# A change to a kernel

A Trainium2 kernel in Tile. Each change is traced through the code before it is run; then its result is given, and at the end why.

## The inputs

From the reference program:

~~~python
D_MODEL = 1024
BATCH = 1
SEQ = 256
DEPTH = 2
DEC_BATCH = 8
DEC_SEQ = 4
PAST_LEN = 256
PAGE_SIZE = 128
N_BRANCH = 4
POOL_GROUPS = 4
POOL_GROUP_W = 64
POOL_W = POOL_GROUPS * POOL_GROUP_W
POOL_WINDOWS = (2, 4, 8, 16)
POOL_STATE = 15
CONF_W = 256
CONF_K = 31
SCONV_W = 256
SCONV_K = 3
N_HEADS = 8
HEAD_DIM = 64
ATT_W = N_HEADS * HEAD_DIM
IDX_HEADS = 4
IDX_DIM = 64
TOPK_MAX = 256
Q_BLOCK = 128
ROPE_THETA = 10000.0
PE_DIM = 256
D_FF = ((8 * D_MODEL + 3 * 256 - 1) // (3 * 256)) * 256
ALPHA = (2 * DEPTH) ** 0.25
BETA = (8 * DEPTH) ** -0.25
LN_EPS = 1e-5
IN_SPLITS = (N_BRANCH * D_MODEL, POOL_W, 2 * CONF_W, 3 * SCONV_W, ATT_W, ATT_W, ATT_W,
             IDX_HEADS * IDX_DIM, IDX_DIM, IDX_HEADS)
IN_COLS = sum(IN_SPLITS)
kernel_name = 'hybrid_pool_conformer_shortconv_dsa_step'
~~~

The reference program's inputs, by name, type and shape:

~~~text
x_prompt: float32 [1, 256, 1024]
x_sample: float32 [8, 4, 1024]
cache_k: float32 [2, 20, 128, 8, 64]
cache_v: float32 [2, 20, 128, 8, 64]
cache_kidx: float32 [2, 20, 128, 64]
state_pool: float32 [2, 8, 15, 256]
state_conv: float32 [2, 8, 30, 256]
state_sconv: float32 [2, 8, 2, 256]
page_table: int32 [8, 2]
p_prompt: float32 [2, 1, 256, 256]
p_sample: float32 [2, 8, 4, 256]
w_in: float32 [2, 1024, 7492]
pool_mix: float32 [2, 4, 64, 64]
pool_scale: float32 [2, 256]
conv_w: float32 [2, 31, 256]
conv_b: float32 [2, 256]
conv_ln_g: float32 [2, 256]
conv_ln_b: float32 [2, 256]
sconv_w: float32 [2, 3, 256]
w_br_pool: float32 [2, 256, 1024]
w_br_conv: float32 [2, 256, 1024]
w_br_sconv: float32 [2, 256, 1024]
w_br_attn: float32 [2, 512, 1024]
w_o: float32 [2, 1024, 1024]
ln1_g: float32 [2, 1024]
ln1_b: float32 [2, 1024]
w_ffn_in: float32 [2, 1024, 5632]
w_ffn_out: float32 [2, 2816, 1024]
w_pe: float32 [2, 256, 1024]
w_pg: float32 [2, 1024, 1024]
ln2_g: float32 [2, 1024]
ln2_b: float32 [2, 1024]
~~~

## The kernel

This version passes the check below. Parts that the changes do not touch are left out, as marked.

~~~python
import math
from contextlib import ExitStack
import numpy as np
import concourse.bass as bass
import concourse.tile as tile
from concourse import mybir
from concourse.bass import ds
F32 = mybir.dt.float32
F32R = mybir.dt.float32r
I32 = mybir.dt.int32
AF = mybir.ActivationFunctionType
OP = mybir.AluOpType
AX = mybir.AxisListType
L = 2
D = 1024
KD = 8
TP = 256
NB = 8
TS = 4
NS = NB * TS
N = TP + NS
H = 8
DH = 64
FF = 2816
KF = FF // 128
PHYS = 20
PG = 128
ALPHA = (2 * L) ** 0.25
EPS = 1e-5
TOP_P = 64
TOP_S = 65
NEG = -3.0e38
MARK = -3.3e38
BIG = -(2.0 ** 100)
NK = TP + TS
KP = PG + TS // 2
G = 8
C_GATE, C_POOL, C_CONF, C_SC, C_Q, C_K, C_V, C_QI, C_KI = 0, 4096, 4352, 4864, 5632, 6144, 6656, 7168, 7424
CE = 30 + TP + NB * 34
PE_ = 15 + TP + NB * 19
SE = 2 + TP + NB * 6
NTILES = L * (27 * 8 + 32 * 8 + 80 + 64 + 44 * 8 + 176 + 16 + 64)
NGROUPS = NTILES // G
def constants():
# ... lines 45 to 47 left out
    pos = np.concatenate([np.arange(TP), np.tile(TP + np.arange(TS), NB)]).astype(np.float32)
    ang = (pos[:, None] * inv[None, :]).astype(np.float32)
    cos, sin = np.cos(ang).T, np.sin(ang).T
    c["cos"] = np.tile(cos, (4, 1))
    c["sin"] = np.tile(np.concatenate([-sin, sin]), (2, 1))
# ... lines 53 to 85 left out
CONST, COFF, SELH = constants()
PAR = {"pool_scale": (0, 2), "conv_b": (2, 2), "cg": (4, 2), "cb": (6, 2), "g1": (8, 8), "b1": (16, 8),
       "g2": (24, 8), "b2": (32, 8), "conv_w": (40, 62), "sconv_w": (102, 6), "mix": (108, 256)}
NPAR = 364
LAG = 3
NWARM = 3
VECTOR, BOTH = (0,), (0, 1)
class Task:
    def __init__(self, gen, low):
        self.gen, self.wake, self.done, self.low, self.needs = gen, 0, False, low, BOTH
class Builder:
    AHEAD_DMA, AHEAD_HI, AHEAD_LO = 5, 3, 2
    NAX, NB_, NS_ = 4, 14, 9
    def __init__(self, tc, ctx, d):
        self.tc, self.nc, self.d = tc, tc.nc, d
        p = lambda name, **k: ctx.enter_context(tc.tile_pool(name=name, **k))
# ... lines 102 to 113 left out
        self.ax_freed = []
        self.hold = False
    def mm(self):
        return self.ps.tile([128, 512], F32, name="mm", tag="mm", bufs=4)
    def ax(self):
        return self.ps.tile([128, 512], F32, name="ax", tag="ax", bufs=self.NAX)
    def s(self, dt=F32, n=N):
        return self.sb.tile([128, n], dt, name="s", tag="s", bufs=self.NS_)
    def b(self, shape, dt=F32):
        self.b_live += 1
        assert self.b_live <= self.NB_, "no slot"
        return self.sb.tile(shape, dt, name="b", tag="b", bufs=self.NB_)
    def free(self, n=1):
        self.b_live -= n
    def get_b(self, shape, dt=F32):
        while self.b_live >= self.NB_:
            yield 1
        return self.b(shape, dt)
    def drop_ax(self, tick):
        self.ax_live -= sum(n for t, n in self.ax_freed if t <= tick)
        self.ax_freed = [f for f in self.ax_freed if f[0] > tick]
    def get_ax(self, n=1):
        self.drop_ax(self.tick)
        while self.ax_live + n > self.NAX:
            yield 1
            self.drop_ax(self.tick)
        self.ax_live += n
        t = [self.ax() for _ in range(n)]
        return t[0] if n == 1 else t
    def free_ax(self, n=1):
        self.ax_freed.append((self.tick + 1, n))
    def c(self, k):
        i, o, n = COFF[k]
        return self.cts[i][:, o:o + n]
    def par(self, k):
        o, n = PAR[k]
        return self.prm[:, o:o + n]
    def start(self, gen, low=False):
        t = Task(gen, low)
        self.tasks.append(t)
        return t
    def step(self, t):
        try:
            r = next(t.gen)
        except StopIteration:
            t.done = True
            self.tasks.remove(t)
            return
        if isinstance(r, int):
            t.wake = self.tick + r
        elif r is VECTOR or r is BOTH:
            t.needs = r
        else:
            self.left[0] -= r[0]
            self.left[1] -= r[1]
    def side(self):
        self.tick += 1
        for i in range(2):
            self.left[i] = min(self.left[i], 0.0) + self.budget[i]
        can = lambda t: not t.done and t.wake <= self.tick and all(self.left[i] > 0 for i in t.needs)
        while True:
            ready = [t for t in self.tasks if can(t)]
            if not ready:
                break
            ready = [t for t in ready if not t.low] or ready
            for t in ready:
                if can(t):
                    self.step(t)
    def cost(self, d, a):
        self.left[0] -= d
        self.left[1] -= a
    def finish(self, t):
        n = 0
        while not t.done:
            if t.wake <= self.tick:
                self.step(t)
            else:
                self.tick += 1
                for u in list(self.tasks):
                    if u is not t and u.wake <= self.tick:
                        self.step(u)
            n += 1
            assert n < 3000, "stuck"
    def fetch(self, g, only=0):
        nc = self.nc
        to = [min(g + a, NGROUPS - 1) if only in (0, i + 1) else -1
              for i, a in enumerate((self.AHEAD_DMA, self.AHEAD_HI, self.AHEAD_LO))]
        while self.ndma <= to[0]:
            for i in range(len(cut(self.ndma))):
                self.load(i)
        while self.nhi <= to[1]:
            for i in range(len(cut(self.nhi))):
                self.high(i)
        while self.nlo <= to[2]:
            for i in range(len(cut(self.nlo))):
                self.low(i)
    def load(self, i):
        g, c = self.ndma, cut(self.ndma)
        if i == 0:
            self.raw[g] = self.wp.tile([128, G * 128], F32, name="wraw", tag="wraw", bufs=4)
        self.nc.sync.dma_start(self.raw[g][:, c[i]], self.d["w"][g][:, c[i]])
        self.ndma += i == len(c) - 1
    def high(self, i):
        g, c = self.nhi, cut(self.nhi)
        if i == 0:
            self.hi[g] = self.wp.tile([128, G * 128], F32R, name="whi", tag="whi", bufs=4)
        self.nc.scalar.activation(self.hi[g][:, c[i]], self.raw[g][:, c[i]], AF.Copy)
        self.nhi += i == len(c) - 1
    def low(self, i):
        g, c = self.nlo, cut(self.nlo)
        if i == 0:
            self.lo[g] = self.wp.tile([128, G * 128], F32R, name="wlo", tag="wlo", bufs=3)
        self.nc.vector.tensor_tensor(self.lo[g][:, c[i]], self.raw[g][:, c[i]], self.hi[g][:, c[i]].bitcast(F32),
                                     op=OP.subtract)
        if i == len(c) - 1:
            self.raw.pop(g)
            self.nlo += 1
    def W(self, key):
        n = len(self.keys)
        self.keys.append(key)
        g, i = divmod(n, G)
        if i == 0:
            self.hi.pop(g - 1, None)
            self.lo.pop(g - 1, None)
            self.group = g
            self.fetch(g, 1 if self.hold else 0)
            self.side()
        return self.hi[g][:, i * 128:(i + 1) * 128], self.lo[g][:, i * 128:(i + 1) * 128]
    def mm3(self, out, key, rh, rl, first, last):
        wh, wl = self.W(key)
        m = self.nc.tensor.matmul
        m(out, wh, rh, start=first, stop=False)
        m(out, wh, rl, start=False, stop=False)
        m(out, wl, rh, start=False, stop=last)
    def proj(self, name, cols, rh, rl, nk, row0=0, bank=None):
        outs = [(bank or self.mm)() for _ in cols]
        for k in range(nk):
            for o, c in zip(outs, cols):
                self.mm3(o[:, :N], (name, self.l, row0 + k * 128, c), rh[:, k], rl[:, k], k == 0, k == nk - 1)
        return [o[:, :N] for o in outs]
    def outer(self, name, cols, rh, rl, nk):
        outs = []
        def part(k):
            if not outs:
                outs.extend((self.mm if i < 4 else self.ax)()[:, :N] for i in range(len(cols)))
            n, m = 0, self.nc.tensor.matmul
            while n < len(cols):
                now = min(room(len(self.keys)), len(cols) - n) if k < nk - 1 else 1
                early = len(self.keys) < 2 * G
                w = [(outs[i], *self.W((name, self.l, k * 128, cols[i]))) for i in range(n, n + now)]
                for o, wh, wl in w:
                    m(o, wh, rh[:, k], start=k == 0, stop=False)
                for second in ((1, 0) if early else (0, 1)):
                    for o, wh, wl in w:
                        if second:
                            m(o, wh, rl[:, k], start=False, stop=not early and k == nk - 1)
                        else:
                            m(o, wl, rh[:, k], start=False, stop=False)
                n += now
        return outs, part
    def split(self, h, l, src):
        self.nc.scalar.activation(h, src, AF.Copy)
        self.nc.vector.tensor_tensor(l, src, h.bitcast(F32), op=OP.subtract)
    def ln_part(self, k):
        nc, xf = self.nc, self.xf
        if k == 0:
            self.lnt = self.b([128, 4, N])
            self.half = self.s(F32R)
        elif k < 4:
            nc.gpsimd.tensor_tensor(self.half if k == 3 else self.lnt[:, 0], self.lnt[:, 0] if k > 1 else xf[:, 0],
                                    xf[:, k], op=OP.add)
        else:
            self.sqs.append(k)
    def ln_flush(self, n):
        for k in self.sqs[:n]:
            self.ln_square(k)
        del self.sqs[:n]
    def ln_pivot(self, scale=None):
        nc, xf = self.nc, self.xf
        p = self.ax()[:, :N]
        nc.tensor.matmul(p, self.o512, self.half, start=True, stop=True)
        for k in (4, 5, 6, 7):
            if scale:
                nc.vector.scalar_tensor_tensor(xf[:, k], xf[:, k], scale, p, op0=OP.mult, op1=OP.subtract)
            else:
                nc.vector.tensor_tensor(xf[:, k], xf[:, k], p, op=OP.subtract)
        for k in range(4):
            nc.vector.tensor_tensor(xf[:, k], xf[:, k], p, op=OP.subtract)
        self.sqs = [0, 1, 2, 3]
    def ln_square(self, k):
        nc, xf, (sd, sq) = self.nc, self.xf, (self.lnt[:, 1], self.lnt[:, 2])
        if k == 0:
            nc.scalar.activation(sq, xf[:, k], AF.Square)
        elif k < KD - 1:
            t = self.s()
            nc.scalar.activation(t, xf[:, k], AF.Square)
            nc.gpsimd.tensor_tensor(sq, sq, t, op=OP.add)
        else:
            nc.vector.tensor_tensor(self.lnt[:, 0], xf[:, k], xf[:, k], op=OP.mult)
        if k == 5:
            nc.vector.tensor_tensor(sd, xf[:, 4], xf[:, 5], op=OP.add)
        elif k == 6:
            nc.vector.tensor_tensor(sd, sd, xf[:, 6], op=OP.add)
    def ln_warm(self, f=AF.Sqrt):
        t = self.sb.tile([128, 1], F32, name="warm", tag="warm", bufs=1)
        self.nc.scalar.activation(t, self.c("eps"), f)
    def ln(self, g, b, after=None, fill={}):
        nc, xf = self.nc, self.xf
        g, b = self.par(g), self.par(b)
        q = N // 4
        st, mu = self.ax(), self.ax()[:, :N]
        m4, s4 = st[:, :q], st[:, q:2 * q]
        o = self.c("o1024")
        def quarters(out, src, first=False, last=False):
            for j in range(4):
                nc.tensor.matmul(out[32 * j:32 * j + 32], o[:, :32], src[:, q * j:q * j + q], start=first, stop=last)
        d, d2, d7, d72 = self.lnt[:, 1], self.lnt[:, 2], xf[:, KD - 1], self.lnt[:, 0]
        self.fetch(self.group, 3)
        out = {}
        if 0 in fill:
            out[0] = fill[0]()
        nc.tensor.matmul(mu, o, d, start=True, stop=False)
        quarters(m4, d, first=True)
        quarters(m4, d7)
        quarters(s4, d2)
        quarters(s4, d72, last=True)
        nc.tensor.matmul(mu, o, d7, start=False, stop=True)
        if 1 in fill:
            out[1] = fill[1]()
        t = [self.sb.tile([128, q], F32, name="q", tag="q", bufs=3) for _ in range(3)]
        nc.scalar.activation(t[0], m4, AF.Square)
        nc.vector.tensor_tensor(t[1], s4, t[0], op=OP.subtract)
        if 0 in fill:
            out[0]()
        nc.scalar.activation(t[2], t[1], AF.Sqrt, bias=self.c("eps"))
        mus = self.lnt[:, 3]
        nc.scalar.activation(mus, mu, AF.Copy)
        self.fetch(self.group - 1, 2)
        nc.vector.reciprocal(t[1], t[2])
        if 1 in fill:
            out[1]()
        rs = self.ax()[:, :N]
        for j in range(4):
            nc.tensor.matmul(rs[:, q * j:q * j + q], self.c("ident")[:, 32 * j:32 * j + 1].to_broadcast([128, 128]),
                             t[1], start=True, stop=True)
        if 2 in fill:
            out[2] = fill[2]()
        nd = 2 if after else 3
        for k in range(nd):
            nc.vector.tensor_tensor(xf[:, k], xf[:, k], mu, op=OP.subtract)
        for k in range(nd, KD):
            nc.gpsimd.tensor_tensor(xf[:, k], xf[:, k], mus, op=OP.subtract)
        ys = {}
        def first(k):
            y = ys[k] = self.s()
            nc.vector.tensor_tensor(y, xf[:, k], rs, op=OP.mult)
            if after:
                nc.scalar.activation(self.xh[:, k], y, AF.Identity, bias=b[:, k:k + 1], scale=g[:, k:k + 1])
        def second(k):
            y = ys.pop(k)
            if not after and k not in (3, 7):
                nc.scalar.activation(xf[:, k], y, AF.Identity, bias=b[:, k:k + 1], scale=g[:, k:k + 1])
            else:
                nc.vector.tensor_scalar(xf[:, k], y, g[:, k:k + 1], b[:, k:k + 1], op0=OP.mult, op1=OP.add)
            if after:
                nc.vector.tensor_tensor(self.xl[:, k], xf[:, k], self.xh[:, k].bitcast(F32), op=OP.subtract)
            elif k in (0, 1, 3, 5, 6, 7):
                c = slice(k - 1 if k in (3, 5) else k, k + 1)
                nc.sync.dma_start(self.d["y"][:, c], xf[:, c])
        first(0)
        if 2 in fill:
            out[2]()
        second(0)
        first(1)
        for k in range(2, KD + 2):
            if k < KD:
                first(k)
            if k <= KD:
                second(k - 1)
            if k == 2:
                self.hold = False
                self.fetch(self.group)
            if after:
                after(k - 2)
                if k == 7:
                    self.ln_warm(AF.Sigmoid)
        self.free()
    def rope(self, out, ps, rows):
        nc = self.nc
        sw = self.s()
        for a in range(0, rows, 64):
            nc.scalar.activation(sw[a:a + 32], ps[a + 32:a + 64], AF.Copy)
            nc.scalar.activation(sw[a + 32:a + 64], ps[a:a + 32], AF.Copy)
        nc.vector.tensor_tensor(out, ps[:rows], self.c("cos")[:rows], op=OP.mult)
        nc.gpsimd.tensor_tensor(sw[:rows], sw[:rows], self.c("sin")[:rows], op=OP.mult)
        nc.gpsimd.tensor_tensor(out, out, sw[:rows], op=OP.add)
        self.cost(1.0, 1.3)
    def qkv(self, qs):
        nc, l = self.nc, self.l
        x = (self.xh, self.xl, KD)
        qi = self.sb.tile([128, 2, N], F32, name="qi", tag="qi", bufs=1)
        ki = self.sb.tile([128, N], F32, name="ki", tag="ki", bufs=1)
        wi = self.sb.tile([4, N], F32, name="wi", tag="wi", bufs=1)
        self.q, self.k, self.v, self.qi, self.ki, self.wi = (*(self.b([128, 4, N]) for _ in range(3)), qi, ki, wi)
        q, k, v = self.q, self.k, self.v
        for i in range(2):
            self.rope(qi[:, i], qs[i], 128)
        a, = self.proj("w_in", [C_KI], *x, bank=self.ax)
        self.rope(ki[:64], a, 64)
        nc.scalar.activation(wi, a[64:68], AF.Copy)
        nc.gpsimd.dma_start(self.d["kio"][l], ki[:64])
        self.idx = [self.start(self.index_prompt()), self.start(self.index_sample())]
        for c in range(4):
            self.rope(q[:, c], self.proj("w_in", [C_Q + 128 * c], *x)[0], 128)
        for c in range(4):
            self.rope(k[:, c], self.proj("w_in", [C_K + 128 * c], *x)[0], 128)
        nc.gpsimd.dma_start(self.d["ko"][l], k)
        for c in range(4):
            nc.scalar.activation(v[:, c], self.proj("w_in", [C_V + 128 * c], *x)[0], AF.Copy)
            self.cost(0, 0.3)
        nc.gpsimd.dma_start(self.d["vo"][l], v)
    def seg(self, e, c, st, w):
        return (e[:, c, st:st + TP],
                e[:, c, st + TP:st + TP + NB * w].rearrange("p (b w) -> p b w", b=NB)[:, :, w - TS:w])
    def state(self, name, n):
        e = self.b([128, 2, n + TP + NB * (n + TS)])
        self.nc.gpsimd.memset(e[:, :, :n], 0.0)
        self.nc.sync.dma_start(e[:, :, n + TP:], self.d[name][self.at])
        return e
    def ahead(self, l):
        self.at = l
        self.prm_next = self.sb.tile([128, NPAR], F32, name="prm", tag="prm", bufs=2)
        self.ce = self.state("conv_st", 30)
        self.nc.sync.dma_start(self.prm_next, self.d["par"][l])
    def conf_start(self, l):
        self.l = l
        return self.outer("w_in", [C_CONF + 256, C_CONF, C_CONF + 384, C_CONF + 128, C_QI, C_QI + 128],
                          self.xh, self.xl, KD)
    def conf_proj(self, a):
        nc, l = self.nc, self.l
        ce = self.ce
        for c in range(2):
            t = self.s()
            nc.scalar.activation(t, a[2 * c], AF.Sigmoid)
            ga = a[2 * c + 1]
            p, s = self.seg(ce, c, 30, 34)
            nc.vector.tensor_tensor(p, ga[:, :TP], t[:, :TP], op=OP.mult)
            nc.vector.tensor_tensor(s, bt(ga[:, TP:]), bt(t[:, TP:]), op=OP.mult)
            self.cost(0.5, 0.3)
        nc.gpsimd.dma_start(self.d["convo"][l], ce[:, :, TP:])
    def sconv_proj(self):
        nc, l = self.nc, self.l
        x = (self.xh, self.xl, KD)
        se = self.state("sconv_st", 2)
        sb = self.b([128, 2, N])
        for c in range(2):
            a, = self.proj("w_in", [C_SC + 256 + 128 * c], *x)
            t = self.s()
            nc.scalar.activation(t, a, AF.Copy)
            a, = self.proj("w_in", [C_SC + 512 + 128 * c], *x)
            p, s = self.seg(se, c, 2, 6)
            nc.vector.tensor_tensor(p, a[:, :TP], t[:, :TP], op=OP.mult)
            nc.vector.tensor_tensor(s, bt(a[:, TP:]), bt(t[:, TP:]), op=OP.mult)
            self.cost(0.5, 0.3)
        for c in range(2):
            a, = self.proj("w_in", [C_SC + 128 * c], *x)
            nc.scalar.activation(sb[:, c], a, AF.Copy)
            self.cost(0, 0.3)
        nc.gpsimd.dma_start(self.d["sconvo"][l], se[:, :, TP:])
        self.se, self.sbg = se, sb
    def sconv(self):
        nc, se, sb = self.nc, self.se, self.sbg
        sw = self.par("sconv_w")
        n = SE - 2
        cc = [self.s(n=n) for _ in range(2)]
        for c in range(2):
            nc.vector.tensor_scalar(cc[c], se[:, c, 0:n], sw[:, 3 * c:3 * c + 1], None, op0=OP.mult)
            yield 0.37, 0
        for i in (1, 2):
            for c in range(2):
                nc.vector.scalar_tensor_tensor(cc[c], se[:, c, i:i + n], sw[:, 3 * c + i:3 * c + i + 1], cc[c],
                                               op0=OP.mult, op1=OP.add)
                yield 0.4, 0
        for c in range(2):
            nc.vector.tensor_tensor(sb[:, c, :TP], cc[c][:, :TP], sb[:, c, :TP], op=OP.mult)
            nc.vector.tensor_tensor(bt(sb[:, c, TP:]),
                                    cc[c][:, TP:].rearrange("p (b w) -> p b w", b=NB)[:, :, 2:6],
                                    bt(sb[:, c, TP:]), op=OP.mult)
            yield 0.45, 0
        self.free()
        self.br["sconv"] = yield from self.parts(sb)
    def pool_proj(self):
        nc, l = self.nc, self.l
        x = (self.xh, self.xl, KD)
        pe = self.state("pool_st", 15)
        for c in range(2):
            u, = self.proj("w_in", [C_POOL + 128 * c], *x)
            p, s = self.seg(pe, c, 15, 19)
            nc.scalar.activation(p, u[:, :TP], AF.Copy)
            nc.scalar.activation(s, bt(u[:, TP:]), AF.Copy)
            self.cost(0, 0.5)
        nc.gpsimd.dma_start(self.d["poolo"][l], pe[:, :, TP:])
        self.pe = pe
    def pool(self):
        nc, pe = self.nc, self.pe
        yield VECTOR
        s1 = yield from self.get_b([128, 2, PE_])
        s2 = yield from self.get_b([128, 2, PE_])
        add = nc.vector.tensor_tensor
        n = PE_
        add(s1[:, :, 1:], pe[:, :, 1:], pe[:, :, :n - 1], op=OP.add)
        yield 0.9, 0
        add(s2[64:, 0, 3:], s1[64:, 0, 3:], s1[64:, 0, 1:n - 2], op=OP.add)
        yield 0.5, 0
        add(s2[:, 1, 3:], s1[:, 1, 3:], s1[:, 1, 1:n - 2], op=OP.add)
        yield 0.5, 0
        add(s1[:, 1, 7:], s2[:, 1, 7:], s2[:, 1, 3:n - 4], op=OP.add)
        yield 0.5, 0
        add(s2[64:, 1, 15:], s1[64:, 1, 15:], s1[64:, 1, 7:n - 8], op=OP.add)
        yield 0.5, 0
        pd = yield from self.get_b([128, 2, N])
        ic = self.c("icnt").rearrange("p (c t) -> p c t", c=2)
        iw = self.c("iwin")
        for c in range(2):
            for r0, src in ((0, s1), (64, s2)):
                rr = slice(r0, r0 + 64)
                sp, ss = self.seg(src, c, 15, 19)
                ep, es = self.seg(pe, c, 15, 19)
                t = self.sb.tile([128, 16], F32, name="t16", tag="t16", bufs=2)
                nc.vector.tensor_tensor(t[rr], sp[rr, :16], ic[rr, c], op=OP.mult)
                nc.vector.scalar_tensor_tensor(pd[rr, c, 16:TP], sp[rr, 16:], iw[rr, c:c + 1], ep[rr, 16:],
                                               op0=OP.mult, op1=OP.subtract)
                nc.vector.tensor_tensor(pd[rr, c, :16], t[rr], ep[rr, :16], op=OP.subtract)
                nc.vector.scalar_tensor_tensor(bt(pd[rr, c, TP:]), ss[rr],
                                               iw[rr, c:c + 1], es[rr], op0=OP.mult, op1=OP.subtract)
                yield 0.65, 0
        yield BOTH
        self.free(3)
        yield 1
        mix = self.par("mix")
        o = yield from self.get_b([128, 2, 2, N], F32R)
        aa = yield from self.get_ax(2)
        for c in range(2):
            nc.tensor.matmul(aa[c][:, :N], mix[:, 128 * c:128 * (c + 1)], pd[:, c], start=True, stop=True)
        for c in range(2):
            sc = self.par("pool_scale")[:, c:c + 1]
            nc.scalar.activation(o[:, 0, c], aa[c][:, :N], AF.Copy, scale=sc)
            yield 0, 0.4
        yield 1
        for c in range(2):
            sc = self.par("pool_scale")[:, c:c + 1]
            nc.vector.scalar_tensor_tensor(o[:, 1, c], aa[c][:, :N], sc, o[:, 0, c].bitcast(F32),
                                           op0=OP.mult, op1=OP.subtract)
            yield 0.4, 0
        self.free()
        self.free_ax(2)
        self.br["pool"] = (o[:, 0], o[:, 1])
    def parts(self, src):
        o = yield from self.get_b([128, 2, 2, N], F32R)
        for c in range(2):
            self.nc.scalar.activation(o[:, 0, c], src[:, c], AF.Copy)
            yield 0, 0.4
        yield 1
        for c in range(2):
            self.nc.vector.tensor_tensor(o[:, 1, c], src[:, c], o[:, 0, c].bitcast(F32), op=OP.subtract)
            yield 0.4, 0
        self.free()
        return o[:, 0], o[:, 1]
    def conv(self):
# ... lines 583 to 598 left out
        for c in range(2):
            e = es[c]
            e = bass.AP(tensor=e.tensor, offset=e.offset, ap=[list(e.ap[0]), [34, NB], [1, TS], [1, 31]])
            nc.vector.tensor_tensor(pr, e, w[:, None, None, 31 * c:31 * c + 31].to_broadcast([128, NB, TS, 31]),
                                    op=OP.mult)
# ... lines 604 to 611 left out
        yield 1
        mu, var = yield from self.get_ax(2)
        mu, var = mu[:, :N], var[:, :N]
        for c in range(2):
            nc.tensor.matmul(mu, self.c("o1024"), cv[:, c], start=c == 0, stop=c == 1)
        sq = [self.s(), self.s()]
        for c in range(2):
            nc.vector.scalar_tensor_tensor(cv[:, c], mu, -4.0, cv[:, c], op0=OP.mult, op1=OP.add)
            yield 0.4, 0
        for c in range(2):
# ... lines 622 to 624 left out
        for c in range(2):
            nc.tensor.matmul(var, self.c("o1024"), sq[c], start=c == 0, stop=c == 1)
        sd = self.s()
        nc.scalar.activation(sd, var, AF.Sqrt, bias=self.c("eps"), scale=4.0)
# ... lines 629 to 650 left out
    def topk(self, sc, rows, n, k):
# ... lines 652 to 654 left out
        for r in range(-(-k // 8)):
            left = min(8, k - 8 * r)
            m = self.sb.tile([128, 8], F32, name="m8", tag="m8", bufs=6)
# ... lines 658 to 664 left out
    def index_prompt(self):
# ... lines 666 to 670 left out
        wp = self.sb.tile([128, 2, 4], F32, name="wp", tag="wp", bufs=1)
        a = yield from self.get_ax()
        for i in range(2):
            nc.tensor.transpose(a[:, 4 * i:4 * i + 4], self.wi[:, 128 * i:128 * (i + 1)], self.c("ident")[:4, :4])
        nc.vector.tensor_copy(wp, a[:, :8].rearrange("p (i h) -> p i h", i=2))
        yield 0.1, 0
        self.free_ax()
        self.bad = {}
        for i in range(2):
# ... lines 680 to 683 left out
            for h in range(4):
                r = slice(64 * (h % 2), 64 * (h % 2) + 64)
                nc.tensor.matmul(a[h % 2][:, h // 2], self.qi[r, h // 2, 128 * i:128 * (i + 1)], self.ki[r, :n],
                                 start=True, stop=True)
            for e in range(2):
                nc.scalar.activation(rl[:, e::2], a[e], AF.Relu, scale=0.0625)
# ... lines 690 to 692 left out
            sc = self.sb.tile([128, 256], F32, name="sc", tag="sc", bufs=2)
# ... lines 694 to 708 left out
    def attn_prompt(self):
# ... lines 710 to 713 left out
        vs = self.sb.tile([NS, 512], F32, name="vs", tag="vs", bufs=1)
        for i in range(3):
            rows = 128 if i < 2 else NS
            a = yield from self.get_ax()
            for c in range(4):
                nc.tensor.transpose(a[:rows, 128 * c:128 * (c + 1)], self.v[:, c, 128 * i:128 * i + rows], ident)
            nc.scalar.activation(vt[:, i] if i < 2 else vs, a[:rows], AF.Copy)
            self.free_ax()
# ... lines 722 to 727 left out
        for i in range(2):
            n = 128 * (i + 1)
            hb = 4 // (i + 1)
            while i not in self.bad:
                yield 1
            st = self.sb.tile([128, 3, 8], F32, name="st", tag="st", bufs=2)
            lgs = []
            for h1 in range(0, 8, 2 * hb):
# ... lines 736 to 739 left out
                for h in range(h1, h1 + 2 * hb):
                    r = slice(64 * (h % 2), 64 * (h % 2) + 64)
                    nc.tensor.matmul(a[h % 2][:, (h - h1) // 2], self.q[r, h // 2, 128 * i:128 * (i + 1)],
                                     self.k[r, h // 2, :n], start=True, stop=True)
                yield 1
                hs = slice(h1, h1 + 2 * hb)
# ... lines 746 to 750 left out
                self.free_ax(2)
                nc.vector.tensor_reduce(st[:, 0, hs], lg, axis=AX.X, op=OP.max)
                yield 0.06 + 2 * hb * n / 960, 0
                nc.vector.tensor_scalar(st[:, 0, hs], st[:, 0, hs], -0.125, None, op0=OP.mult)
                yield 0.1, 0
            yield 1
            for h in range(8):
                lg = lgs[h // (2 * hb)][:, h % (2 * hb)]
                nc.scalar.activation(lg, lg, AF.Exp, scale=0.125, bias=st[:, 0, h:h + 1], accum_out=st[:, 1, h:h + 1])
            yield 0, 2.56 + 8 * (0.3 + n / 1200)
            yield 2
            nc.vector.reciprocal(st[:, 2], st[:, 1])
            yield 0.2, 0
            for h in range(8):
                lg = lgs[h // (2 * hb)][:, h % (2 * hb)]
                nc.vector.tensor_scalar(lg, lg, st[:, 2, h:h + 1], None, op0=OP.mult)
                yield 0.06 + n / 1920, 0
            yield 1
            pts = []
            for kc in range(i + 1):
                pt = yield from self.get_b([128, 8, 128])
                pts.append(pt)
                for h0 in range(0, 8, 4):
                    a = yield from self.get_ax()
                    v = a.rearrange("p (h q) -> p h q", h=4)
                    for h in range(h0, h0 + 4):
                        lg = lgs[h // (2 * hb)]
                        nc.tensor.transpose(v[:, h - h0], lg[:, hb * (h % 2) + h % (2 * hb) // 2,
                                                             128 * kc:128 * (kc + 1)], ident)
                    nc.scalar.activation(pt[:, h0:h0 + 4], v, AF.Copy)
# ... lines 781 to 786 left out
            for c in range(4):
                for kc in range(i + 1):
                    for s in range(2):
                        nc.tensor.matmul(o[64 * s:64 * s + 64, c], vt[:, kc, 128 * c + 64 * s:128 * c + 64 * s + 64],
                                         pts[kc][:, 2 * c + s], start=kc == 0, stop=kc == i)
            self.free(len(pts))
# ... lines 793 to 800 left out
    def load_kidx(self):
        nc, l, d = self.nc, self.l, self.d
        self.kx = self.sb.tile([128, 4, NK], F32, name="kv", tag="kv", bufs=4)
        rows = slice(PHYS * l, PHYS * (l + 1))
        for b in range(NB):
            for g in range(2):
                i = 2 * b + g
                if i not in self.page:
                    self.page[i] = nc.sync.value_load(self.pt[0:1, i:i + 1], min_val=0, max_val=PHYS - 1)
                nc.sync.dma_start(self.kx[64 * (b % 2):64 * (b % 2) + 64, b // 2, 128 * g:128 * (g + 1)],
# ... lines 811 to 813 left out
    def load_pages(self, which, f):
        nc, l, d = self.nc, self.l, self.d
        rows = slice(PHYS * l, PHYS * (l + 1))
        out = []
        for b in range(4 * f, 4 * f + 4):
            t = self.sb.tile([128, 2, 4, KP if which == "ck" else PG], F32, name="kv", tag="kv", bufs=4)
            for g in range(2):
                nc.sync.dma_start(t[:, g].rearrange("p c k -> p (c k)"),
                                  d[which][rows][ds(self.page[2 * b + g], 1)].rearrange("a p k -> p (a k)"))
            out.append(t)
        yield 1
        return out
    def add_new(self, kt, f):
        for b, t in enumerate(kt, 4 * f):
            new = self.k[:, :, TP + TS * b:TP + TS * (b + 1)].rearrange("p c (g r) -> p g c r", g=2)
            self.nc.scalar.activation(t[:, :, :, PG:], new, AF.Copy)
            yield 0, 0.22
        yield 1
    def index_sample(self):
# ... lines 833 to 847 left out
        for p in range(4):
            nc.tensor.matmul(a[32 * p:32 * p + 32, :NK], self.qibd[:, p].rearrange("p r h t -> p (r h t)"),
                             self.kx[:, p], start=True, stop=True)
        nc.tensor.matmul(a[:, 288:288 + NS], self.c("hsel")[:4], self.wi[:, TP:], start=True, stop=True)
        rl = self.sb.tile([128, NK], F32, name="rls", tag="rls", bufs=1)
        nc.scalar.activation(rl, a[:, :NK], AF.Relu, scale=0.0625)
        yield 0, 0.4
        ws = self.sb.tile([128, NS], F32, name="ws", tag="ws", bufs=1)
# ... lines 856 to 859 left out
        a = yield from self.get_ax()
        nc.tensor.matmul(a[:NS, :NK], ws, rl, start=True, stop=True)
        sc = self.sb.tile([NS, NK], F32, name="scs", tag="scs", bufs=1)
        nc.scalar.activation(sc[:, :TP], a[:NS, :TP], AF.Copy)
# ... lines 864 to 867 left out
        sbias = self.sb.tile([NS, 2, KP], F32R, name="wi", tag="wi", bufs=1)
# ... lines 869 to 872 left out
    def attn_sample(self):
# ... lines 874 to 876 left out
        for c in range(4):
            for s in range(2):
                nc.scalar.activation(self.qbd[64 * s:64 * s + 64, c, :, 2 * c + s],
                                     self.q[64 * s:64 * s + 64, c, TP:].rearrange("p (b t) -> p b t", b=NB), AF.Copy)
                yield 0, 0.22
        while self.sbias is None or "attn" not in self.br:
            yield 1
        dp = self.br["attn"]
        yield 1
        for f in range(2):
# ... lines 887 to 890 left out
            a = yield from self.get_ax()
            nc.tensor.matmul(a[:, :NK], self.selh[:, 128 * f:128 * (f + 1)],
                             self.sbias.rearrange("p g k -> p (g k)"), start=True, stop=False)
            for c in range(4):
                for j in range(4):
                    nc.tensor.matmul(a[32 * j:32 * j + 32, :NK],
                                     self.qbd[:, c, 4 * f + j].rearrange("p h t -> p (h t)"),
                                     kt[j][:, :, c], start=False, stop=c == 3)
            yield 1
            st = self.sb.tile([128, 3], F32, name="sts", tag="sts", bufs=2)
            nc.vector.tensor_reduce(st[:, 0:1], a[:, :NK], axis=AX.X, op=OP.max)
            yield 0.4, 0
            nc.vector.tensor_scalar(st[:, 0:1], st[:, 0:1], -0.125, None, op0=OP.mult)
            yield 0.1, 0
            vc = yield from self.load_pages("cv", f)
            p = self.sb.tile([128, 2, KP], F32, name="rls", tag="rls", bufs=1)
            nc.scalar.activation(p.rearrange("p g k -> p (g k)"), a[:, :NK], AF.Exp, scale=0.125, bias=st[:, 0:1], accum_out=st[:, 1:2])
            self.free_ax()
            yield 0, 0.5
            yield 1
            pn = self.sb.tile([128, NB, 2, TS // 2], F32, name="ws", tag="ws", bufs=1)
            for g in range(2):
                nc.vector.tensor_tensor(pn[:, :, g], p[:, None, g, PG:].to_broadcast([128, NB, TS // 2]),
                                        self.c("own")[:, NB * f:NB * (f + 1), None].to_broadcast([128, NB, TS // 2]),
                                        op=OP.mult)
            nc.vector.reciprocal(st[:, 2:3], st[:, 1:2])
            yield 0.2, 0
            yield 1
            a = yield from self.get_ax()
            for kc in range(2):
                nc.tensor.transpose(a[:, 128 * kc:128 * (kc + 1)], p[:, kc, :PG], ident)
            nc.tensor.transpose(a[:NS, 256:384], pn.rearrange("p b g r -> p (b g r)"), ident)
            pt = self.sb.tile([128, 3, 128], F32, name="pst", tag="pst", bufs=1)
            nc.scalar.activation(pt[:, :2], a[:, :256].rearrange("p (k r) -> p k r", k=2), AF.Copy)
# ... lines 925 to 928 left out
            a = yield from self.get_ax()
            nc.tensor.matmul(a, pt[:NS, 2], self.vs, start=True, stop=False)
            for kc in range(2):
                for j in range(4):
                    nc.tensor.matmul(a[32 * j:32 * j + 32], pt[:, kc, 32 * j:32 * j + 32], vc[j][:, kc].rearrange("p c k -> p (c k)"),
                                     start=False, stop=kc == 1)
            m = yield from self.get_b([128, 512])
            nc.scalar.activation(m, a, AF.Copy, scale=st[:, 2:3])
            self.free_ax()
            yield 0, 0.65
            yield 1
            a = yield from self.get_ax()
            for c in range(4):
                nc.tensor.transpose(a[:, 128 * c:128 * (c + 1)], m[:, 128 * c:128 * (c + 1)], ident)
            self.free()
            w = slice(TP + 16 * f, TP + 16 * f + 16)
            own = []
            for s in range(2):
                r = slice(64 * s, 64 * s + 64)
                e = a[r, 4 * s:]
                e = bass.AP(tensor=e.tensor, offset=e.offset, ap=[list(e.ap[0]), [128 + 8, 4], [32, 4], [1, TS]])
                own.append((e, *(t[r, :, w].rearrange("p c (j t) -> p c j t", j=4) for t in dp)))
            for e, hi, lo in own:
# ... lines 952 to 959 left out
    def gate(self, i, spare=False):
        for j in range(KD):
            a, = self.proj("w_in", [C_GATE + 1024 * i + 128 * j], self.xh, self.xl, KD)
            g = self.xf[:, j] if spare else self.sb.tile([128, N], F32, name="g", tag="g", bufs=9)
            self.nc.scalar.activation(g, a, AF.Sigmoid)
            self.cost(0, 0.3)
            self.gates[i, j] = g
    def branch(self, i, name, nk, first=False):
        nc = self.nc
        h, l = self.br.pop(name)
        for j in range(KD):
            a, = self.proj("w_br_" + name, [128 * j], h, l, nk)
            g = self.gates.pop((i, j))
            self.cost(0.37, 0)
            if first:
                nc.vector.tensor_tensor(self.m[:, j], a, g, op=OP.mult)
            else:
# ... lines 977 to 980 left out
    def big(self, dt):
        a, b = self.b([128, 4, N], dt), self.b([128, 4, N], dt)
        return Pair(a, b)
    def pe_load(self, l):
        nc = self.nc
        pin = self.b([128, 2, N])
        nc.sync.dma_start(pin, self.d["p"][l])
        self.pr = self.b([128, 2, 2, N], F32R)
        self.split(self.pr[:, 0], self.pr[:, 1], pin)
        self.free()
    def pe_proj(self, l, js, bank=None):
        aa = []
        for j in js:
            a = (bank or self.mm)()[:, :N]
            for k in range(2):
                self.mm3(a, ("w_pe", l, 128 * k, 128 * j), self.pr[:, 0, k], self.pr[:, 1, k], k == 0, k == 1)
            aa.append(a)
        def out():
            for j, a in zip(js, aa):
                self.nc.scalar.activation(self.pp[j // 4][:, j % 4], a, AF.Copy)
        return out
    def layer(self, l, outs):
# ... lines 1003 to 1005 left out
        self.conf_proj(outs[:4])
        conv = self.start(self.conv(), low=True)
        self.qkv(outs[4:])
        attn = [self.start(self.attn_prompt()), self.start(self.attn_sample())]
# ... lines 1010 to 1012 left out
        pool = self.start(self.pool())
        self.gate(0, spare=True)
        self.gate(2)
        self.m = self.sb.tile([128, KD, N], F32, name="m", tag="m", bufs=1)
        self.finish(pool)
        self.branch(0, "pool", 2, first=True)
        self.finish(sconv)
        self.branch(2, "sconv", 2)
        self.gate(1, spare=True)
        self.gate(3)
        for t in self.idx + attn:
# ... lines 1024 to 1027 left out
        self.drop_ax(self.tick + 1)
        assert not self.tasks and self.ax_live == 0 and self.b_live == 2 + l, (self.ax_live, self.b_live)
        self.mh, self.ml = self.big(F32R), self.big(F32R)
        outs, part = self.outer("w_o", [128 * j for j in range(4)], self.mh, self.ml, KD)
# ... lines 1032 to 1035 left out
        def lower(j, t):
            nc.vector.tensor_tensor(self.ml[:, j], t, self.mh[:, j].bitcast(F32), op=OP.subtract)
        t = None
        for j in range(KD):
            a = self.ax()[:, :N]
            for k in range(2):
                self.mm3(a, ("w_br_conv", l, 128 * k, 128 * j), h[:, k], lo[:, k], k == 0, k == 1)
# ... lines 1043 to 1069 left out
        self.pp[1] = self.sb.tile([128, 4, N], F32, name="m", tag="m", bufs=1)
# ... lines 1071 to 1073 left out
        hid = {}
        def swiglu(first, pairs):
            ts = [self.s() for _ in pairs]
            for t, (hg, hu) in zip(ts, pairs):
                nc.scalar.activation(t, hg, AF.Sigmoid)
            for t, (hg, hu) in zip(ts, pairs):
                nc.vector.tensor_tensor(t, t, hg, op=OP.mult)
            for i, (t, (hg, hu)) in enumerate(zip(ts, pairs), first):
                nc.vector.tensor_tensor(t, t, hu, op=OP.mult)
                if i % 2 == 0:
# ... lines 1084 to 1086 left out
                nc.scalar.activation(h[:, 0, i % 2], t, AF.Copy)
            for i, t in enumerate(ts, first):
                h = hid[i]
                nc.vector.tensor_tensor(h[:, 1, i % 2], t, h[:, 0, i % 2].bitcast(F32), op=OP.subtract)
        swiglu(0, [outs[2 * i:2 * i + 2] for i in range(3)])
        for i in range(3, KF):
            bank = self.ax if i == 3 else None
            swiglu(i, [[self.proj("w_ffn_in", [c + 128 * i], self.xh, self.xl, KD, bank=bank)[0] for c in (0, FF)]])
        for j in range(KD):
# ... lines 1096 to 1103 left out
        def gated(j, a):
            nc.scalar.activation(a, a, AF.Sigmoid)
            if j in (5, 6):
                self.ln_flush(3)
            elif j == 7:
                self.ln_warm()
            nc.vector.tensor_tensor(a, a, self.pp[j // 4][:, j % 4], op=OP.mult)
            nc.vector.tensor_tensor(self.xf[:, j], self.xf[:, j], a, op=OP.add)
            self.ln_part(j)
            if j >= 6:
                self.ln_flush(1)
# ... lines 1115 to 1132 left out
    def run(self):
        nc, d = self.nc, self.d
        self.xf = self.cst.tile([128, KD, N], F32, name="xf")
        self.xh = self.cst.tile([128, KD, N], F32R, name="xh")
        self.xl = self.cst.tile([128, KD, N], F32R, name="xl")
        zero = nc.const_aps.tensor(0.0, (128, N), F32)
        warm = self.ax()[:, :N]
        for _ in range(NWARM):
            nc.tensor.matmul(warm, zero[:, :128], zero, start=True, stop=True)
        def move(k, queue):
            queue.dma_start(self.xf[:, k], d["x"][:, k])
        def parts(k):
            nc.vector.tensor_copy(self.xh[:, k], self.xf[:, k])
            nc.vector.tensor_tensor(self.xl[:, k], self.xf[:, k], self.xh[:, k].bitcast(F32), op=OP.subtract)
# ... lines 1147 to 1159 left out
        outs, part = self.conf_start(0)
        self.hold = True
        parts(ks[0])
        for i in range(3):
# ... lines 1164 to 1182 left out
        parts(ks[5])
        self.hold = False
        self.cts = {}
        for i in range(2):
            self.cts[i] = self.cst.tile([128, CONST[i].shape[1]], F32, name=f"const{i}")
        nc.sync.dma_start(self.cts[0], d["const0"])
        self.pt = self.cst.tile([1, 2 * NB], I32, name="pt")
# ... lines 1190 to 1192 left out
        self.qbd = self.cst.tile([128, 4, NB, H, TS], F32, name="qbd")
        nc.gpsimd.memset(self.qbd, 0.0)
        self.qibd = self.cst.tile([128, 4, 2, 4, TS], F32, name="qibd")
# ... lines 1196 to 1199 left out
        self.selh = self.cst.tile([NS, 256], F32R, name="selh")
# ... lines 1201 to 1203 left out
        self.o512 = self.cst.tile([128, 128], F32R, name="o512")
# ... lines 1205 to 1208 left out
def bt(a):
    return a.rearrange("p (b t) -> p b t", b=NB)
EDGES = {0: (0, 2, 4, 8), 1: (0, 4, 8)}
def cut(g):
    e = EDGES.get(g, (0, G))
    return [slice(a * 128, b * 128) for a, b in zip(e, e[1:])]
def room(n):
    g, i = divmod(n, G)
    return next(e for e in EDGES.get(g, (0, G)) if e > i) - i
class Pair:
    def __init__(self, a, b):
        self.t = a, b
    def __getitem__(self, i):
        k = i[1]
        return self.t[k // 4][:, k % 4]
INS = {
# ... lines 1225 to 1229 left out
OUTS = {
# ... lines 1231 to 1233 left out
def build():
    import concourse.bacc as bacc
    nc = bacc.Bacc("TRN2", target_bir_lowering=False, num_devices=1)
    d = {}
    for name, shape in INS.items():
        dt = I32 if name == "page" else F32
        d[name] = nc.dram_tensor(f"in_{name}_dram", shape, dt, kind="ExternalInput").ap()
    for name, shape in OUTS.items():
        d[name] = nc.dram_tensor(f"out_{name}_dram", shape, F32, kind="ExternalOutput").ap()
# ... lines 1243 to 1246 left out
def feature_major(a):
    t, f = a.shape
    return np.ascontiguousarray(a.T.reshape(f // 128, 128, t).transpose(1, 0, 2))
def tokens(p, s):
    return np.concatenate([p.reshape(-1, p.shape[-1]), s.reshape(-1, s.shape[-1])])
def lay_out(inp, keys):
# ... lines 1253 to 1264 left out
    def put(k, v):
        o, n = PAR[k]
        par[:, :, o:o + n] = v
# ... lines 1268 to 1285 left out
    def ext(state, n):
        e = np.zeros((L, 128, 2, NB, n + TS), f)
        e[..., :n] = state.reshape(L, NB, n, 2, 128).transpose(0, 4, 3, 1, 2)
        return e.reshape(L, 128, 2, NB * (n + TS))
    a["conv_st"] = ext(inp["state_conv"], 30)
    a["pool_st"] = ext(inp["state_pool"], 15)
    a["sconv_st"] = ext(inp["state_sconv"], 2)
    a["page"] = inp["page_table"].astype(np.int32, copy=False).reshape(1, 2 * NB)
    for k, shape in INS.items():
        assert a[k].shape == shape, (k, a[k].shape, shape)
# ... lines 1296 to 1310 left out
def kernel(**inputs):
    from concourse.bass_utils import run_bass_kernel_spmd as _run
    nc, keys = build()
    r = _run(nc, [lay_out(inputs, keys)], core_ids=[0])
    return collect({k: r.results[0][f"out_{k}_dram"] for k in OUTS})
~~~

## The check

Each version is built for the chip and then run in the instruction-level simulator with its race detector on. The run must end, and the outputs must be finite and agree with the reference within bounds. A version can fail by a data race, a semaphore race, a deadlock, NaN or inf, wrong values, a read of memory that it has not written, or a refusal by the build. The simulator fills memory that was never written with NaN and refuses most reads of bytes that still belong to an earlier tile. Tile gives a tile its slot at its first write; tiles of one tag take their slots in the order in which the code first writes them, while other ready work may be reordered; a deadlock over slots is found when the kernel is built.

## Change 1, to the kernel above

~~~diff
--- before.py
+++ after.py
@@ -321,14 +321,15 @@
         nc, xf = self.nc, self.xf
         g, b = self.par(g), self.par(b)
         q = N // 4
-        st, mu = self.ax(), self.ax()[:, :N]
-        m4, s4 = st[:, :q], st[:, q:2 * q]
+        m4, s4, mu = self.ax()[:, :q], self.ax()[:, :q], self.ax()[:, :N]
         o = self.c("o1024")
         def quarters(out, src, first=False, last=False):
             for j in range(4):
                 nc.tensor.matmul(out[32 * j:32 * j + 32], o[:, :32], src[:, q * j:q * j + q], start=first, stop=last)
         d, d2, d7, d72 = self.lnt[:, 1], self.lnt[:, 2], xf[:, KD - 1], self.lnt[:, 0]
-        self.fetch(self.group, 3)
+        group = self.group
+        if not after:
+            self.fetch(group, 3)
         out = {}
         if 0 in fill:
             out[0] = fill[0]()
@@ -343,11 +344,11 @@
         t = [self.sb.tile([128, q], F32, name="q", tag="q", bufs=3) for _ in range(3)]
         nc.scalar.activation(t[0], m4, AF.Square)
         nc.vector.tensor_tensor(t[1], s4, t[0], op=OP.subtract)
-        if 0 in fill:
-            out[0]()
         nc.scalar.activation(t[2], t[1], AF.Sqrt, bias=self.c("eps"))
         mus = self.lnt[:, 3]
         nc.scalar.activation(mus, mu, AF.Copy)
+        if 0 in fill:
+            out[0]()
         self.fetch(self.group - 1, 2)
         nc.vector.reciprocal(t[1], t[2])
         if 1 in fill:
@@ -383,8 +384,9 @@
         first(0)
         if 2 in fill:
             out[2]()
+        first(1)
+        self.fetch(group, 3)
         second(0)
-        first(1)
         for k in range(2, KD + 2):
             if k < KD:
                 first(k)
~~~

### Trace

1. Hunks in order.
   - Hunk 1a: `st`, which held `m4` and `s4` in columns 0:72 and 72:144 of one PSUM bank, becomes two `ax` tiles. `ln` opens three `ax` tiles before `rs`, and `ax` has 4 bufs.
   - Hunk 1b: `group` is saved. `fetch(group, 3)` (DVE low parts into `wlo`) runs early only when `after` is absent.
   - Hunk 2: `out[0]()` moves below the Sqrt and the `mus` copy.
   - Hunk 3: `first(1)` moves above `second(0)`, with `fetch(group, 3)` between them.

2. Sizes. N = 256 + 32 = 288, so q = 72. `m4` and `s4` are [128, 72] fp32 views, 288 bytes per partition, each at column 0 of its own 2 KiB bank. `mu` and `rs` use 288 columns. All are legal TensorE outputs.

3. Which matmuls open each sum? The four calls are unchanged: `quarters(m4, d, first=True)`, `quarters(m4, d7)`, `quarters(s4, d2)`, `quarters(s4, d72, last=True)`. Inside, `start=first`, and `first` defaults to False.
   For j = 0, m4[0:32] gets start=True and then start=False. The same holds for j = 1 through j = 3 at partitions 32, 64 and 96, so the mean sum opens properly in every quadrant. `mu` opens with `start=True` too.

4. Who opens `s4`? Before the change, `quarters(m4, d, first=True)` covered all four quadrants of the shared bank. PSUM Partial Sum Buffer in the Trainium skill states that a first_mm write clears the written bits over the whole 2 KiB bank on the quadrants written. Columns 72:144 then had clear bits, and the `d2` matmul overwrote them. That clear was the only opening `s4` had.

5. After the change the `m4` clear touches only `m4`'s bank. Does anything clear `s4`'s bank between its earlier tile and `quarters(s4, d2)`? The new tile has no memset and no start=True matmul. At j = 0, s4[0:32, 0:72] is written with start=False, at j = 3 s4[96:128] likewise, and the `d72` round is also start=False. Nothing printed closes this.

6. What state is left in that slot? `ax` slots serve 288-column projections, for example `a = self.ax()[:, :N]` in `layer` with `mm3(... "w_br_conv" ...)`, and the pivot `p = self.ax()[:, :N]`. Each writes columns 0:288 on all four quadrants, setting the bits of columns 0:72. ACT and DVE accesses do not clear bits. With four slots cycled through a layer's work before the first `ln`, whichever slot `s4` takes has set bits there. The `d2` result is therefore added to the previous tile's values.

7. Consequence: `s4` = stale + E[x²]. Then `t[1] = s4 - t[0]`, Sqrt, reciprocal and `rs` follow, and `y = xf * rs` scales every feature of each token. A stale projection value or pivot mean enters the variance directly, far above rounding error. If it were more negative than the variance, Sqrt would see a negative input, which makes NaN a secondary possibility. An ownership check that treated PSUM accumulation as a read would instead report an old tile's bytes. The skill describes the hardware effect as wrong numbers without an error.

8. Is there a race on the bank? The slot's former readers are accessors of the former tile, and Tile makes the new tile's first write wait for their release. The stale data is reached in order, so this is not a data race.

9. Slots: can `rs` obtain a bank? `m4` ends at the Square and `s4` at the subtract, both before `rs`, so `m4`, `s4`, `mu`, `rs` fit in four. Fill callbacks could use `ax` through `pe_proj(..., bank=...)`, and with two such tiles plus three, moving `out[0]()` behind the `mus` copy could matter. The `ln` call sites are in left-out `layer` lines, so this stays open.

10. Delayed `fetch(group, 3)`: fills call `W`, which indexes `self.lo[g]`, and under `hold` only DMA is fetched. Low parts reach two groups beyond the last full fetch. Whether a fill goes farther is in left-out lines too. The saved `group` keeps the later call's target the same as before.

11. Hunk 3: `ys` holds y0 and y1 together, against nine `s` buffers. The loop already runs `first(k)` before `second(k-1)`: at k = 2, y1 and y2 are live, and at k = 8 only `second(7)` remains. `first(1)` reads xf[:, 1] after its mean subtraction and `second(0)` pops y0. This closes.

12. Weighing: the missing opening of `s4` is met in the first `ln` on every schedule. Open slot and weight-ahead questions rank lower for lack of printed lines. The forecast is finite but wrong normalization, with refusal of an old tile's bytes as the nearest alternative and NaN after it.

Verdict before the run: it gives wrong values (chance of passing: 4 in 100).

### Result

The version read memory that it had not written, or went out of bounds.

~~~text
RuntimeError: Attempt to read data for psum tensor ax_3719 (id: 143) accessed memory that's potentially conflicting with
  - ax_3470 (line 119, 
~~~

## Trying a fix

Steps 5 and 7: `ax_3719` fits the unopened `s4`, whose accumulation reads `ax_3470`'s bytes; line 119 is `ax`'s allocation, and the message is cut there. `s4` needs its own start. Likewise `m4` lost the stop that `s4` gave their shared bank, so its `d7` round should close it.

~~~diff
--- before.py
+++ after.py
@@ -336,6 +336,6 @@
         nc.tensor.matmul(mu, o, d, start=True, stop=False)
         quarters(m4, d, first=True)
-        quarters(m4, d7)
-        quarters(s4, d2)
+        quarters(m4, d7, last=True)
+        quarters(s4, d2, first=True)
         quarters(s4, d72, last=True)
         nc.tensor.matmul(mu, o, d7, start=False, stop=True)
~~~

Each quadrant of `s4` now opens with an overwrite, and its `d72` round adds to that alone; `m4` opens and closes in a separate bank, so neither start clears the other's bits. No tile is added. The refusal came from a memory read rather than from slot allocation, which speaks against a deadlock over four `ax` slots. What remains is a later fault hidden by this stop, perhaps in the moved fetches or fills. A pass is likely. Chance of passing: 90 in 100.

The patched version passed the check.

The run confirms that `quarters(s4, d2, first=True)` cures the refused read; the patched version was not run on a chip. All of change 1 stays: three `ax` tiles before `rs`, the late `out[0]()`, the early `first(1)` and the delayed `fetch(group, 3)`. No order is added or given up. The added `last=True` on `m4` was not tested alone, so the run does not show that it was needed.

## Why change 1 failed

An accumulating matmul adds to the old contents where written-bits are set, so the simulator treats it as a read, and bits left by an earlier tile make it a read of that tile's bytes. Before the change, the start that opened `m4` cleared the bits of `s4` too, in the bank they shared. By the page PSUM — Partial Sum Buffer of the Trainium skill, a chip would add stale sums to the variance wherever the bits are set, giving wrong numbers without an error (not run).

The trace in hindsight. Steps 4 and 5 reached the cause; the forecast outcome was wrong. Step 7 named the right outcome, "an ownership check that treated PSUM accumulation as a read", but set it aside, and step 12 ranked finite wrong values first. That assumed the simulator would carry the stale sum through to the outputs. The stated check already says that it refuses a read of bytes that still belong to an earlier tile, so it stops at the matmul, before any output is compared.

Step 6 holds for the first `ln` as far as the printed lines go. The eight `w_br_conv` tiles of `layer`, each 288 columns wide, come after `assert not self.tasks`, so they pass through the four `ax` slots after any narrow transpose of the index and attention tasks. Only a tile in the left-out lines behind them whose last `start=True` matmul clears the bank, with columns 0:72 not written at or after it, could leave those columns clear; a narrow tile can do so, and so can a wide one written in pieces, as `rs` is.

The doubts of steps 9 and 10 were not faults in this kernel: the patched version keeps three `ax` tiles before `rs`, the late `out[0]()` and the delayed `fetch(group, 3)`, and it passed.

To carry over. When a change separates PSUM regions that shared a bank, find for each region what opens it before its first accumulate: a `start=True` matmul that clears its bank and quadrants. If there is none and the region still holds an earlier tile's bytes with the bits set, this simulator refuses the accumulate as a read of the earlier tile, before any wrong value reaches an output.
